# A change to a kernel

A Trainium2 kernel in Tile. Each change is traced through the code before it is run; then its result is given, and at the end why.

## The inputs

From the reference program:

~~~python
D_MODEL = 1024
BATCH = 1
SEQ = 512
DEPTH = 1
N_BRANCH = 4
BRANCH_WIDTH = 512
EPS = 1e-6
Q_BLOCK = 128
GM_GROUPS = 4
GM_CHUNK = 128
GM_GROUP_DIM = BRANCH_WIDTH // GM_GROUPS
DSA_HEADS = 4
DSA_HEAD_DIM = BRANCH_WIDTH // DSA_HEADS
DSA_LATENT = 128
IDX_HEADS = 4
IDX_DIM = 64
TOPK_MAX = 256
CONV_WIDTH = 3
FOX_HEADS = 4
FOX_HEAD_DIM = BRANCH_WIDTH // FOX_HEADS
W = BRANCH_WIDTH
IN_SPLITS = (
    W, W, W,
    W, DSA_LATENT, IDX_HEADS * IDX_DIM, IDX_DIM, IDX_HEADS, W,
    W, W, W, W,
    W, W, W, FOX_HEADS, W,
    N_BRANCH * D_MODEL,
)
IN_WIDTH = sum(IN_SPLITS)
kernel_name = "hybrid_parallel_gated_mixers"
_drawn_inputs = setup_inputs
def setup_inputs(seed: int = 0) -> dict:
    key = jax.random.key(seed)
    ks = jax.random.split(key, 16)
    f32 = jnp.float32
    nrm = lambda k, shp, sc: jax.random.normal(k, shp, f32) * sc
    return {
        'x': nrm(ks[0], (BATCH, SEQ, D_MODEL), 1.0),
        'norm_g': 1.0 + nrm(ks[1], (DEPTH, D_MODEL), 0.05),
        'w_in': nrm(ks[2], (DEPTH, D_MODEL, IN_WIDTH), D_MODEL ** -0.5),
        'gm_ln_g': 1.0 + nrm(ks[3], (DEPTH, W), 0.05),
        'gm_ln_b': nrm(ks[4], (DEPTH, W), 0.02),
        'gm_w_s': nrm(ks[5], (DEPTH, GM_GROUPS, GM_CHUNK, GM_CHUNK), GM_CHUNK ** -0.5),
        'gm_b_s': 1.0 + nrm(ks[6], (DEPTH, GM_GROUPS, GM_CHUNK), 0.1),
        'dsa_kv_g': 1.0 + nrm(ks[7], (DEPTH, DSA_LATENT), 0.05),
        'dsa_w_uk': nrm(ks[8], (DEPTH, DSA_HEADS, DSA_LATENT, DSA_HEAD_DIM), DSA_LATENT ** -0.5),
        'dsa_w_uv': nrm(ks[9], (DEPTH, DSA_HEADS, DSA_LATENT, DSA_HEAD_DIM), DSA_LATENT ** -0.5),
        'conv_w': nrm(ks[10], (DEPTH, CONV_WIDTH, W), CONV_WIDTH ** -0.5),
        'fox_b_f': jax.random.uniform(ks[11], (DEPTH, FOX_HEADS), f32, minval=1.0, maxval=4.0),
        'w_branch': nrm(ks[12], (DEPTH, N_BRANCH, W, D_MODEL), W ** -0.5),
        'w_out': nrm(ks[13], (DEPTH, D_MODEL, D_MODEL), 0.5 * D_MODEL ** -0.5),
        'final_g': 1.0 + nrm(ks[14], (D_MODEL,), 0.05),
    }
def setup_inputs(seed=0):
    import zlib
    import numpy as np
    out = dict(_drawn_inputs(seed))
    spreads = {}
    factors = {'gm_ln_g': 8.0, 'gm_ln_b': 51.332, 'gm_b_s': 3.536, 'dsa_kv_g': 8.0, 'fox_b_f': 29.088}
    for name, (base, spread) in spreads.items():
        noise = np.random.default_rng([zlib.crc32(name.encode()), seed]).standard_normal(out[name].shape)
        drawn = base * np.exp(spread * noise) if base else spread * noise
        out[name] = __import__('jax').numpy.asarray(drawn.astype(out[name].dtype))
    for name, factor in factors.items():
        out[name] = (out[name] * factor).astype(out[name].dtype)
    return out
~~~

## The kernel

This version passes the check below.

~~~python
from contextlib import ExitStack, contextmanager
import concourse.bass as bass
import concourse.tile as tile
from concourse import mybir
from concourse.masks import make_identity
from concourse._compat import with_exitstack
F32 = mybir.dt.float32
F32R = mybir.dt.float32r
AF = mybir.ActivationFunctionType
ALU = mybir.AluOpType
AX = mybir.AxisListType
EPS = 1e-6
BIG = 1e30
TAKEN = -3e38
P = 128
S = 512
D = 1024
W = 512
NT = S // P
NK = D // P
NH = 4
TOPK = 128
A_U, A_V, A_Z = 0, 512, 1024
B_Q, B_C, B_QI, B_KI, B_WI, B_Z = 1536, 2048, 2176, 2432, 2496, 2500
C_B, C_C, C_X, C_Z = 3012, 3524, 4036, 4548
D_Q, D_K, D_V, D_F, D_Z = 5060, 5572, 6084, 6596, 6600
GATES = 7112
@with_exitstack
def hybrid_kernel(ctx: ExitStack, tc, x, norm_g, w_in, gm_ln_g, gm_ln_b, gm_w_s, gm_b_s,
                  dsa_kv_g, dsa_w_uk, dsa_w_uv, conv_w, fox_b_f, w_branch, w_out, final_g, out):
    nc = tc.nc
    x, w_in, out = x[0], w_in[0], out[0]
    PSUM = bass.MemoryType.PSUM
    const = ctx.enter_context(tc.tile_pool(name="const", bufs=1))
    wpool = ctx.enter_context(tc.tile_pool(name="wpool", bufs=1))
    sb = ctx.enter_context(tc.tile_pool(name="sb", bufs=1))
    mm = ctx.enter_context(tc.tile_pool(name="mm", bufs=4, space=PSUM))
    at = ctx.enter_context(tc.tile_pool(name="at", bufs=4, space=PSUM))
    def big(name, dtype=F32R, shape=(P, 4, 512)):
        return sb.tile(list(shape), dtype, tag="big", name=name, bufs=8)
    def qk_tile(name, dtype=F32R, shape=(P, 4, 512)):
        return sb.tile(list(shape), dtype, tag="qk", name=name, bufs=2)
    def pt_tile(name, dtype=F32R, shape=(P, 4, 512)):
        return sb.tile(list(shape), dtype, tag="pt", name=name, bufs=2)
    def pair(name):
        return big(name + "h"), big(name + "l")
    def tmp(name, dtype=F32, cols=S):
        return sb.tile([P, cols], dtype, tag="tmp", name=name, bufs=9)
    def small(name, cols=1, bufs=4):
        return sb.tile([P, cols], F32, tag=name, name=name, bufs=bufs)
    def psum(name):
        return at.tile([P, S], F32, tag="at", name=name)
    def bcast_rows(src, n):
        return bass.AP(tensor=src.tensor, offset=src.offset, ap=[[0, P], [1, n]])
    weights_by = {"eng": nc.vector}
    def split(hi, lo, src, scale=None, eng=nc.vector):
        if scale is None:
            nc.scalar.activation(hi, src, AF.Copy)
            eng.tensor_tensor(lo, src, hi.bitcast(F32), op=ALU.subtract)
        else:
            nc.scalar.activation(hi, src, AF.Copy, scale=scale)
            nc.vector.scalar_tensor_tensor(lo, src, scale, hi.bitcast(F32),
                                           op0=ALU.mult, op1=ALU.subtract)
    def mm3(ps, lh, ll, rh, rl, start, stop):
        nc.tensor.matmul(ps, lh, rh, start=start, stop=False)
        nc.tensor.matmul(ps, lh, rl, start=False, stop=False)
        nc.tensor.matmul(ps, ll, rh, start=False, stop=stop)
    def rsqrt(dst, src, scale, n=1):
        v = small("rs_v", n) if n == 1 else small("rs_w", n, 1)
        nc.vector.tensor_scalar(v, src, scale, EPS, op0=ALU.mult, op1=ALU.add)
        nc.gpsimd.tensor_tensor(dst, v, negh[:, 0:n], op=ALU.pow)
    def raw_tile(shape, name):
        return wpool.tile(shape, F32, tag="raw", name=name, bufs=2)
    def load_w(col):
        raw = raw_tile([P, NK, 256], "raw")
        nc.sync.dma_start(raw, w_in[:, col:col + 256].rearrange("(k p) c -> p k c", p=P))
        return raw
    def wtiles(shape):
        return tuple(wpool.tile(shape, F32R, tag="w" + s, name="w" + s, bufs=4) for s in "hl")
    def unit(raw, s):
        wh, wl = wtiles([P, NK, P])
        split(wh, wl, raw[:, :, s * P:(s + 1) * P], eng=weights_by["eng"])
        return wh, wl
    def proj_fm(wu, m=P):
        wh, wl = wu
        ps = mm.tile([P, S], F32, tag="mm", name="ps_fm")
        for k in range(NK):
            nc.tensor.matmul(ps[:m], wh[:, k, :], hh[:, k, :], start=(k == 0), stop=False)
            nc.tensor.matmul(ps[:m], wh[:, k, :], hl[:, k, :], start=False, stop=False)
            if k == 4:
                point()
        for k in range(NK):
            nc.tensor.matmul(ps[:m], wl[:, k, :], hh[:, k, :], start=False, stop=(k == NK - 1))
        return ps
    def load_tm(w, half, cols):
        raw = raw_tile([P, 4, 512], "rawt")
        nc.sync.dma_start(raw, w[half * 512:(half + 1) * 512, cols].rearrange("(k p) c -> p k c", p=P))
        return raw
    def units_tm(w, cols):
        us = []
        for half in range(2):
            raw = load_tm(w, half, cols)
            for j in range(2):
                wh, wl = wtiles([P, 2, 512])
                split(wh, wl, raw[:, 2 * j:2 * j + 2, :])
                us.append((wh, wl))
        return us
    def term_tm(ps, ah, al, wh, wl, k):
        nc.tensor.matmul(ps, ah, wh, start=(k == 0), stop=False)
        nc.tensor.matmul(ps, ah, wl, start=False, stop=False)
        nc.tensor.matmul(ps, al, wh, start=False, stop=(k == NK - 1))
    order = mybir.DependencyInfo(mybir.DependencyClass.NoSync, mybir.DependencyReason.DATA)
    @contextmanager
    def in_order():
        code = nc.cur_bb.bb.instructions
        start, last = len(code), {}
        yield
        for i in code[start:]:
            if i.engine in (mybir.EngineType.PE, mybir.EngineType.DVE, mybir.EngineType.Activation):
                if i.engine in last:
                    tc.add_manual_dep(i, last[i.engine].name, order, reason="in_order")
                last[i.engine] = i
    topk_steps, attn_steps = [], []
    rate = {"topk": 0, "attn": 0}
    def step(q, n):
        while n > 0 and q:
            try:
                next(q[0])
                n -= 1
            except StopIteration:
                q.pop(0)
    def point():
        step(topk_steps, rate["topk"])
        step(attn_steps, rate["attn"])
    xts = [pt_tile("xt", F32, (P, 2, D)) for _ in range(2)]
    xs2 = [qk_tile("xs", F32, (P, 2, D)) for _ in range(2)]
    gB = big("gB", F32, (P, D))
    dvr = [raw_tile([P, 4, 512], "rawt") for _ in range(2)]
    dvw = [pair("dvw") for _ in range(2)]
    def load_x(t):
        nc.sync.dma_start(xts[t // 2][:, t % 2, :], x[t * P:(t + 1) * P, :])
    def load_dv(i):
        nc.sync.dma_start(dvr[i // 2][:, (i % 2) * 2:(i % 2) * 2 + 2, :],
                          w_in[i * 256:(i + 1) * 256, D_V:D_V + W].rearrange("(k p) c -> p k c", p=P))
    g1 = big("g1", F32, (1, D))
    load_x(0)
    nc.sync.dma_start(g1, norm_g)
    load_dv(0)
    load_x(1)
    load_dv(1)
    load_dv(2)
    load_dv(3)
    load_x(2)
    load_x(3)
    ident = const.tile([P, P], F32, name="ident")
    make_identity(nc, ident)
    negh = const.tile([P, 8], F32, name="negh")
    nc.vector.memset(negh, -0.5)
    nc.gpsimd.partition_broadcast(gB, g1)
    causal = const.tile([P, P], F32, name="causal")
    nc.gpsimd.memset(causal, 0.0)
    nc.gpsimd.affine_select(out=causal, in_=causal, compare_op=ALU.is_ge, fill=-BIG, base=0,
                            pattern=[[-1, P]], channel_multiplier=1)
    up = const.tile([P, S], F32R, name="up")
    hh = const.tile([P, NK, S], F32R, name="hh")
    hl = const.tile([P, NK, S], F32R, name="hl")
    def norm_x(t):
        xt = xts[t // 2][:, t % 2, :]
        xs = xs2[t // 2][:, t % 2, :]
        ss = small("ss")
        nc.scalar.activation(xs, xt, AF.Square, accum_out=ss)
        rs = small("rs")
        rsqrt(rs, ss, 1.0 / D)
        for half in range(2):
            hs = slice(half * 512, half * 512 + 512)
            nc.vector.scalar_tensor_tensor(xs[:, hs], xt[:, hs], rs, gB[:, hs],
                                           op0=ALU.mult, op1=ALU.mult)
        return xs
    def transposed_x(t, xs):
        for half in range(2):
            pt = at.tile([P, 4, P], F32, tag="at", name="pt")
            for j in range(4):
                k = half * 4 + j
                nc.tensor.transpose(pt[:, j, :], xs[:, k * P:(k + 1) * P], ident)
            split(hh[:, half * 4:half * 4 + 4, t * P:(t + 1) * P],
                  hl[:, half * 4:half * 4 + 4, t * P:(t + 1) * P], pt)
    def dv_split(i):
        js = slice((i % 2) * 2, (i % 2) * 2 + 2)
        wh, wl = dvw[i // 2]
        split(wh[:, js, :], wl[:, js, :], dvr[i // 2][:, js, :])
    ps_dv = [mm.tile([P, W], F32, tag="mm", name="ps_dv") for _ in range(NT)]
    def dv_product(t, i):
        ts_ = slice(t * P, (t + 1) * P)
        for k in (2 * i, 2 * i + 1):
            wh, wl = dvw[k // 4]
            term_tm(ps_dv[t], hh[:, k, ts_], hl[:, k, ts_], wh[:, k % 4, :], wl[:, k % 4, :], k)
    with in_order():
        warm = psum("warm")
        for _ in range(20):
            nc.tensor.transpose(warm[:, 0:P], ident, ident)
        xs = norm_x(0)
        dv_split(0)
        transposed_x(0, xs)
        xs = norm_x(1)
        dv_product(0, 0)
        dv_split(1)
        transposed_x(1, xs)
        dv_product(0, 1)
        dv_product(1, 0)
        dv_product(1, 1)
        dv_split(2)
        xs = norm_x(2)
        dv_split(3)
        dv_product(0, 2)
        dv_product(1, 2)
        transposed_x(2, xs)
        xs = norm_x(3)
        dv_product(0, 3)
        dv_product(1, 3)
        dv_product(2, 0)
        dv_product(2, 1)
        transposed_x(3, xs)
        dv_product(2, 2)
        dv_product(2, 3)
        for i in range(4):
            dv_product(3, i)
    vfh, vfl = pair("vf")
    for t in range(NT):
        split(vfh[:, t, :], vfl[:, t, :], ps_dv[t])
    upf = tmp("upf")
    nc.gpsimd.memset(upf, 1.0)
    nc.gpsimd.affine_select(out=upf, in_=upf, compare_op=ALU.is_ge, fill=0.0, base=0,
                            pattern=[[1, S]], channel_multiplier=-1)
    nc.vector.tensor_copy(up, upf)
    rows = tmp("rows", cols=P)[0:13, :]
    nc.sync.dma_start(rows[0:12, :], conv_w[0].rearrange("j (t p) -> (j t) p", p=P))
    nc.sync.dma_start(rows[12:13, :], dsa_kv_g)
    bfB = const.tile([P, NH], F32, name="bfB")
    nc.sync.dma_start(bfB, bcast_rows(fox_b_f, NH))
    gmp = big("gmp", F32)
    lgB, lbB, bsB, gw = (gmp[:, i, :] for i in range(4))
    nc.sync.dma_start(lgB, bcast_rows(gm_ln_g, W))
    nc.sync.dma_start(lbB, bcast_rows(gm_ln_b, W))
    nc.sync.dma_start(bsB, bcast_rows(gm_b_s, W))
    nc.sync.dma_start(gw.rearrange("t (g s) -> t g s", s=P), gm_w_s[0].rearrange("g t s -> t g s"))
    rawc = raw_tile([P, NK, P], "rawc")
    nc.sync.dma_start(rawc, w_in[:, B_C:B_C + P].rearrange("(k p) c -> p k c", p=P))
    rawi = raw_tile([P, NK, 72], "rawi")
    for c0, n, src in ((0, 68, B_KI), (68, 4, D_F)):
        nc.sync.dma_start(rawi[:, :, c0:c0 + n],
                          w_in[:, src:src + n].rearrange("(k p) c -> p k c", p=P))
    ps_c = proj_fm(unit(rawc, 0))
    wh, wl = wtiles([P, NK, 72])
    split(wh, wl, rawi)
    ps_i = proj_fm((wh, wl), 72)
    kq = [big("kq", shape=(P, 4, S)) for _ in range(2)]
    wf = tmp("wf")
    nc.vector.tensor_copy(wf[64:72, :], ps_i[64:72, :])
    kf = tmp("kf")
    nc.vector.tensor_copy(kf[0:64], ps_i[0:64])
    nc.sync.dma_start(kf[64:128], kf[0:64])
    kih, khl = kq[0][:, 0, :], kq[0][:, 1, :]
    nc.scalar.activation(kih, kf, AF.Copy)
    nc.scalar.activation(khl[0:64], kf[0:64], AF.Copy)
    nc.vector.tensor_tensor(khl[64:128], kf[64:128], kih[64:128].bitcast(F32), op=ALU.subtract)
    rawq = load_w(B_QI)
    qis = []
    for u in range(2):
        ps = proj_fm(unit(rawq, u))
        qf, qs = tmp("qf"), tmp("qs")
        nc.scalar.activation(qf, ps, AF.Copy)
        nc.sync.dma_start(qs[0:64], qf[64:128])
        nc.sync.dma_start(qs[64:128], qf[0:64])
        even, odd, low = (kq[(2 + 3 * u + i) // 4][:, (2 + 3 * u + i) % 4, :] for i in range(3))
        for dst, own, other in ((even, slice(0, 64), slice(64, 128)), (odd, slice(64, 128), slice(0, 64))):
            nc.scalar.activation(dst[own], qf[own], AF.Copy)
            nc.scalar.activation(dst[other], qs[other], AF.Copy)
            nc.vector.tensor_tensor(low[own], qf[own], dst[own].bitcast(F32), op=ALU.subtract)
        qis += [(even, low), (odd, low)]
        if u == 0:
            sp = psum("sp")
            rp = psum("rp")
            nc.tensor.transpose(rp[:, 0:13], rows, ident[0:13, 0:13])
            for t in range(NT):
                nc.tensor.transpose(sp[:, 8 * t:8 * t + 8], wf[64:72, t * P:(t + 1) * P],
                                    ident[64:72, 64:72])
            prm = const.tile([P, 45], F32, name="prm")
            nc.vector.tensor_copy(prm[:, 0:32], sp[:, 0:32])
            nc.vector.tensor_copy(prm[:, 32:45], rp[:, 0:13])
            wif = prm[:, 0:32].rearrange("p (t c) -> p t c", c=8)
            kvg = prm[:, 44:45]
            sq = tmp("sq")
            nc.scalar.activation(sq, ps_c, AF.Square)
            sqh, sql = (tmp("sq" + s, F32R) for s in "hl")
            split(sqh, sql, sq)
            ms = psum("ms")
            for t in range(NT):
                ts_ = slice(t * P, (t + 1) * P)
                nc.tensor.matmul(ms[:, 2 * t:2 * t + 2], sqh[:, ts_], up[:, P:P + 2],
                                 start=True, stop=False)
                nc.tensor.matmul(ms[:, 2 * t:2 * t + 2], sql[:, ts_], up[:, P:P + 2],
                                 start=False, stop=True)
            rc = small("rc", 2 * NT, 1)
            rsqrt(rc, ms[:, 0:2 * NT], 1.0 / P, 2 * NT)
        else:
            dg = sb.tile([P, NT, P], F32, tag="tmp", name="dg", bufs=9)
            nc.vector.tensor_tensor(dg, ident[:, None, :].to_broadcast([P, NT, P]),
                                    rc[:, 0::2, None].to_broadcast([P, NT, P]), op=ALU.mult)
            dgh, dgl = (tmp("dg" + s, F32R) for s in "hl")
            split(dgh, dgl, dg.rearrange("p t c -> p (t c)"))
            rb_ = psum("rb")
            nc.tensor.matmul(rb_, up[:, P:2 * P], dgh, start=True, stop=False)
            nc.tensor.matmul(rb_, up[:, P:2 * P], dgl, start=False, stop=True)
            cn = tmp("cn")
            nc.scalar.activation(cn, ps_c, AF.Copy)
            nc.vector.tensor_tensor(cn, rb_, cn, op=ALU.mult)
            cth = const.tile([P, S], F32R, name="cth")
            ctl = const.tile([P, S], F32R, name="ctl")
            split(cth, ctl, cn, kvg)
    def flat16(tl):
        return tl.rearrange("p t h -> p (t h)")
    fl = const.tile([P, NT, NH], F32, name="fl")
    nc.vector.tensor_tensor(fl, wif[:, :, 4:8], bfB[:, None, :].to_broadcast([P, NT, NH]), op=ALU.add)
    f16 = flat16(fl)
    na, e_, u_, d_, z_, l_, ls = (const.tile([P, 16], F32, name="ls%d" % i) for i in range(7))
    nc.vector.scalar_tensor_tensor(na, f16, -1.0, f16, op0=ALU.mult, op1=ALU.min)
    nc.scalar.activation(e_, na, AF.Exp)
    nc.vector.tensor_scalar(u_, e_, 1.0, None, op0=ALU.add)
    nc.scalar.activation(l_, u_, AF.Ln)
    nc.vector.tensor_scalar(d_, u_, 1.0, None, op0=ALU.subtract)
    nc.vector.tensor_scalar(z_, d_, 0.0, None, op0=ALU.is_equal)
    nc.vector.tensor_tensor(d_, d_, z_, op=ALU.add)
    nc.vector.reciprocal(d_, d_)
    nc.vector.tensor_tensor(d_, d_, e_, op=ALU.mult)
    nc.vector.tensor_tensor(l_, l_, d_, op=ALU.mult)
    nc.vector.tensor_tensor(z_, z_, e_, op=ALU.mult)
    nc.vector.tensor_tensor(l_, l_, z_, op=ALU.add)
    nc.vector.scalar_tensor_tensor(ls, f16, 0.0, l_, op0=ALU.min, op1=ALU.subtract)
    lsh = const.tile([P, NT, NH], F32R, name="lsh")
    lsl = const.tile([P, NT, NH], F32R, name="lsl")
    split(flat16(lsh), flat16(lsl), ls)
    cq = const.tile([P, NT, NH], F32, name="cq")
    nb = {}
    def cumulate():
        ps = psum("cum")
        for j in range(NT):
            for n, part in enumerate((lsh, lsl)):
                nc.tensor.matmul(ps[0:NH, j * P:], part[:, j, :], up[:, 0:S - j * P],
                                 start=(j == 0 and n == 0), stop=(j == NT - 1 and n == 1))
        cum = tmp("cum")[0:NH, :]
        nc.scalar.activation(cum, ps[0:NH, :], AF.Copy, scale=-1.0)
        yield
        ps = psum("cq")
        for t in range(NT):
            nc.tensor.transpose(ps[:, NH * t:NH * t + NH], cum[:, t * P:(t + 1) * P],
                                ident[0:NH, 0:NH])
        nc.scalar.activation(flat16(cq), ps[:, 0:16], AF.Copy, scale=-1.0)
        nb["rows"] = cum
    def neg_cum(h):
        row = tmp("row")[0:1, :]
        nc.sync.dma_start(row, nb["rows"][h:h + 1, :])
        nb[h] = tmp("nb")
        nc.gpsimd.partition_broadcast(nb[h], row)
    msk = {0: causal}
    def scores_topk():
        scs = {}
        for i in range(1, NT):
            n = (i + 1) * P
            sc = const.tile([P, n], F32, name="sc%d" % i)
            scs[i] = sc
            for h in range(NH):
                both, low = qis[h]
                pp = slice((h % 2) * 64, (h % 2) * 64 + 64)
                qs_ = slice(i * P, (i + 1) * P)
                ps = psum("dots")
                nc.tensor.matmul(ps[:, :n], both[:, qs_], khl[:, :n], start=True, stop=False)
                nc.tensor.matmul(ps[:, :n], low[pp, qs_], kih[pp, :n], start=False, stop=True)
                r = tmp("relu")
                nc.scalar.activation(r[:, :n], ps[:, :n], AF.Relu, scale=0.0625)
                w = wif[:, i, h:h + 1]
                if h == 0:
                    nc.vector.tensor_scalar(sc, r[:, :n], w, None, op0=ALU.mult)
                else:
                    nc.vector.scalar_tensor_tensor(sc, r[:, :n], w, sc, op0=ALU.mult, op1=ALU.add)
                yield
            nc.gpsimd.affine_select(out=sc[:, i * P:], in_=sc[:, i * P:], compare_op=ALU.is_ge,
                                    fill=-BIG, base=0, pattern=[[-1, P]], channel_multiplier=1)
        for r in range(TOPK // 8):
            for i in range(1, NT):
                m8 = sb.tile([P, 8], F32, tag="m8%d" % i, name="m8", bufs=2)
                nc.vector.max(out=m8, in_=scs[i])
                nc.vector.match_replace(out=scs[i], in_to_replace=m8, in_values=scs[i],
                                        imm_value=TAKEN)
                if i != 2:
                    yield
        for i in range(1, NT):
            nc.vector.tensor_scalar(scs[i], scs[i], -2e38, -BIG, op0=ALU.is_gt, op1=ALU.mult)
            msk[i] = scs[i]
        yield
    def attention(qks, vh, vl, o, fox, lag=3):
        jobs = [(h, i) for h in range(NH) for i in range(NT)]
        ls, pts = {}, {}
        def logits(h, i):
            qh, ql, kh, kl = (qks[h][:, j, :] for j in range(4))
            n = (i + 1) * P
            qs = slice(i * P, n)
            ps = psum("lg")
            mm3(ps[:, :n], qh[:, qs], ql[:, qs], kh[:, :n], kl[:, :n], True, True)
            l = tmp("l")
            if fox:
                nc.vector.scalar_tensor_tensor(l[:, :n], ps[:, :n], cq[:, i, h:h + 1],
                                               nb[h][:, :n], op0=ALU.add, op1=ALU.add)
                nc.vector.tensor_tensor(l[:, qs], l[:, qs], causal, op=ALU.add)
            else:
                nc.vector.tensor_tensor(l[:, :n], ps[:, :n], msk[i], op=ALU.add)
            nm = small("nm")
            nc.vector.tensor_reduce(nm, l[:, :n], axis=AX.X, op=ALU.max, negate=True)
            se = small("se")
            nc.scalar.activation(l[:, :n], l[:, :n], AF.Exp, bias=nm, accum_out=se)
            ri = small("ri")
            nc.vector.reciprocal(ri, se)
            nc.scalar.activation(l[:, :n], l[:, :n], AF.Copy, scale=ri)
            ls[h, i] = l
        def transposed(h, i):
            n = (i + 1) * P
            qs = slice(i * P, n)
            if i == 0:
                pts[h] = (pt_tile("pth"), pt_tile("ptl"))
            l = ls.pop((h, i))
            ps = psum("pt_ps")
            for j in range(i + 1):
                nc.tensor.transpose(ps[:, j * P:(j + 1) * P], l[:, j * P:(j + 1) * P], ident)
            split(pts[h][0][:, 0:i + 1, qs], pts[h][1][:, 0:i + 1, qs],
                  ps[:, :n].rearrange("p (j q) -> p j q", q=P))
        def values(h):
            pth, ptl = pts.pop(h)
            ps = psum("po")
            hs = slice(h * P, (h + 1) * P)
            for j in range(NT):
                js = slice(j * P, S)
                mm3(ps[:, js], vh[:, j, hs], vl[:, j, hs], pth[:, j, js], ptl[:, j, js],
                    j == 0, j == NT - 1)
            nc.scalar.activation(o[:, h, :], ps, AF.Copy)
        for s in range(len(jobs) + lag + 1):
            if s < len(jobs):
                while jobs[s][0] not in qks:
                    yield
                logits(*jobs[s])
            if 0 <= s - lag < len(jobs):
                transposed(*jobs[s - lag])
            if s > lag and jobs[s - lag - 1][1] == NT - 1:
                values(jobs[s - lag - 1][0])
            yield
    scale = float(P) ** -0.5
    of = big("of", F32)
    fqk, dqk = {}, {}
    def fox_qk(hp):
        rq = load_w(D_Q + hp * 256)
        rk = load_w(D_K + hp * 256)
        for s in range(2):
            h = 2 * hp + s
            neg_cum(h)
            qk = qk_tile("qk")
            ps = proj_fm(unit(rq, s))
            split(qk[:, 0, :], qk[:, 1, :], ps, scale)
            point()
            ps = proj_fm(unit(rk, s))
            split(qk[:, 2, :], qk[:, 3, :], ps)
            fqk[h] = qk
            point()
    topk_steps.append(cumulate())
    topk_steps.append(scores_topk())
    rate["topk"] = 1
    gps = at.tile([P, NH, P], F32, tag="at", name="gps")
    for g in range(NH):
        nc.tensor.transpose(gps[:, g, :], gw[:, g * P:(g + 1) * P], ident)
    gwt = sb.tile([P, NH, P], F32, tag="tmp", name="gwt", bufs=9)
    nc.vector.tensor_copy(gwt, gps)
    nc.gpsimd.affine_select(out=gwt, in_=gwt, compare_op=ALU.is_ge, fill=0.0, base=0,
                            pattern=[[0, NH], [1, P]], channel_multiplier=-1)
    gws = big("gws", shape=(P, NH, 2, P))
    gwh, gwl = gws[:, :, 0, :], gws[:, :, 1, :]
    split(gwh, gwl, gwt)
    vah, val = pair("va")
    us = units_tm(w_in, slice(A_V, A_V + W))
    for t in range(NT):
        ps = mm.tile([P, W], F32, tag="mm", name="ps_va")
        ts_ = slice(t * P, (t + 1) * P)
        for k in range(NK):
            wh, wl = us[k // 2]
            term_tm(ps, hh[:, k, ts_], hl[:, k, ts_], wh[:, k % 2, :], wl[:, k % 2, :], k)
        st = small("st", 6)
        nc.vector.bn_stats(out=st, in_=ps)
        mv = small("mv", 2)
        nc.vector.bn_aggr(out=mv, in_=st)
        rs = small("rs")
        rsqrt(rs, mv[:, 1:2], 1.0)
        vn = tmp("vn")
        nc.vector.tensor_scalar(vn, ps, mv[:, 0:1], rs, op0=ALU.subtract, op1=ALU.mult)
        nc.gpsimd.tensor_tensor(vn, vn, lgB, op=ALU.mult)
        nc.gpsimd.tensor_tensor(vn, vn, lbB, op=ALU.add)
        split(vah[:, t, :], val[:, t, :], vn)
        step(topk_steps, 4)
    oa = big("oa", F32)
    def mixed(cp):
        ru = load_w(A_U + cp * 256)
        for s in range(2):
            g = 2 * cp + s
            ps = proj_fm(unit(ru, s))
            gs = slice(g * P, (g + 1) * P)
            t1 = sb.tile([P, NT, P], F32, tag="tmp", name="t1", bufs=9)
            for c2 in range(0, NT, 2):
                mx = at.tile([P, 2, 2, P], F32, tag="at", name="mx")
                for c in range(2):
                    nc.tensor.matmul(mx[:, c], vah[:, c2 + c, gs], gws[:, g], start=True, stop=False)
                    nc.tensor.matmul(mx[:, c, 0, :], val[:, c2 + c, gs], gwh[:, g, :],
                                     start=False, stop=True)
                tc_ = t1[:, c2:c2 + 2, :]
                nc.vector.tensor_tensor(tc_, mx[:, :, 0, :], bsB[:, None, gs].to_broadcast([P, 2, P]),
                                        op=ALU.add)
                nc.vector.tensor_tensor(tc_, mx[:, :, 1, :], tc_, op=ALU.add)
            nc.vector.tensor_tensor(oa[:, g, :], ps, t1.rearrange("p c t -> p (c t)"), op=ALU.mult)
            point()
    weights_by["eng"] = nc.gpsimd
    fox_qk(0)
    rate["attn"] = 1
    attn_steps.append(attention(fqk, vfh, vfl, of, True))
    fox_qk(1)
    mixed(0)
    mixed(1)
    par = big("par")
    for i, src in enumerate((dsa_w_uk, dsa_w_uv)):
        u = tmp("u")
        nc.gpsimd.dma_start(u.rearrange("l (h d) -> l h d", d=P), src[0].rearrange("h l d -> l h d"))
        split(par[:, 2 * i, :], par[:, 2 * i + 1, :], u)
    def dsa_qk(hp):
        rq = load_w(B_Q + hp * 256)
        for s in range(2):
            h = 2 * hp + s
            qk = qk_tile("qk")
            ps = proj_fm(unit(rq, s))
            split(qk[:, 0, :], qk[:, 1, :], ps, scale)
            kp = psum("kd_ps")
            hs = slice(h * P, (h + 1) * P)
            mm3(kp, par[:, 0, hs], par[:, 1, hs], cth, ctl, True, True)
            split(qk[:, 2, :], qk[:, 3, :], kp)
            dqk[h] = qk
            point()
    dsa_qk(0)
    step(attn_steps, 100)
    vdh, vdl = pair("vd")
    for t in range(NT):
        ps = psum("vd_ps")
        ts_ = slice(t * P, (t + 1) * P)
        mm3(ps, cth[:, ts_], ctl[:, ts_], par[:, 2, :], par[:, 3, :], True, True)
        split(vdh[:, t, :], vdl[:, t, :], ps)
    step(topk_steps, 100)
    od = big("od", F32)
    attn_steps.append(attention(dqk, vdh, vdl, od, False))
    oc = big("oc", F32)
    def conv(cp):
        rc = load_w(C_C + cp * 256)
        rx = load_w(C_X + cp * 256)
        ccs, cvs = [], []
        for s in range(2):
            ps = proj_fm(unit(rc, s))
            cc = tmp("cc")
            nc.scalar.activation(cc, ps, AF.Copy)
            ccs.append(cc)
            point()
        for s in range(2):
            ct = 2 * cp + s
            ps = proj_fm(unit(rx, s))
            y = ccs[s]
            nc.vector.tensor_tensor(y, ps, y, op=ALU.mult)
            cv = tmp("cv")
            pc = prm[:, 32:44]
            nc.gpsimd.tensor_scalar(cv, y, pc[:, 8 + ct:9 + ct], 1.0, op0=ALU.mult, op1=ALU.mult)
            for j in (1, 0):
                d = 2 - j
                nc.vector.scalar_tensor_tensor(cv[:, d:], y[:, :S - d],
                                               pc[:, 4 * j + ct:4 * j + ct + 1], cv[:, d:],
                                               op0=ALU.mult, op1=ALU.add)
            cvs.append(cv)
            point()
        rb = load_w(C_B + cp * 256)
        for s in range(2):
            ps = proj_fm(unit(rb, s))
            nc.vector.tensor_tensor(oc[:, 2 * cp + s, :], ps, cvs[s], op=ALU.mult)
            point()
    conv(0)
    dsa_qk(1)
    conv(1)
    step(attn_steps, 100)
    weights_by["eng"] = nc.vector
    def gated(col, o):
        y = pair("y")
        for cp in range(2):
            rz = load_w(col + cp * 256)
            for s in range(2):
                ct = 2 * cp + s
                ps = proj_fm(unit(rz, s))
                sg = tmp("sg")
                nc.scalar.activation(sg, ps, AF.Sigmoid)
                nc.gpsimd.tensor_tensor(sg, sg, o[:, ct, :], op=ALU.mult)
                v = tmp("y")
                nc.vector.tensor_tensor(v, ps, sg, op=ALU.mult)
                split(y[0][:, ct, :], y[1][:, ct, :], v)
        return y
    accs = []
    def merge(n, y, first, last):
        yh, yl = y
        pend = []
        def product():
            sg, bh, bl, s, dt = pend.pop()
            pb = psum("pb")
            cs_ = slice(s * P, (s + 1) * P)
            for k in range(NH):
                nc.tensor.matmul(pb, bh[:, k, cs_], yh[:, k, :], start=(k == 0), stop=False)
                nc.tensor.matmul(pb, bh[:, k, cs_], yl[:, k, :], start=False, stop=False)
            for k in range(NH):
                nc.tensor.matmul(pb, bl[:, k, cs_], yh[:, k, :], start=False, stop=(k == NH - 1))
            acc = accs[dt // 4][:, dt % 4, :]
            if first:
                nc.vector.tensor_tensor(acc, pb, sg, op=ALU.mult)
            else:
                nc.vector.tensor_tensor(sg, pb, sg, op=ALU.mult)
                nc.gpsimd.tensor_tensor(acc, acc, sg, op=ALU.add)
            if last is not None:
                mh, ml = last[dt // 4]
                split(mh[:, dt % 4, :], ml[:, dt % 4, :], acc)
        for dq in range(2):
            rb = raw_tile([P, NH, 512], "rawb")
            nc.sync.dma_start(rb, w_branch[0, n, :, dq * 512:(dq + 1) * 512]
                              .rearrange("(k p) c -> p k c", p=P))
            if first:
                accs.append(big("acc", F32))
            for dp in range(2):
                rg = load_w(GATES + n * D + (2 * dq + dp) * 256)
                bh, bl = wtiles([P, NH, 256])
                split(bh, bl, rb[:, :, dp * 256:(dp + 1) * 256])
                for s in range(2):
                    ps = proj_fm(unit(rg, s))
                    sg = tmp("sg")
                    nc.scalar.activation(sg, ps, AF.Sigmoid)
                    if pend:
                        product()
                    pend.append((sg, bh, bl, s, 4 * dq + 2 * dp + s))
        product()
    merge(2, gated(C_Z, oc), True, None)
    merge(0, gated(A_Z, oa), False, None)
    merge(3, gated(D_Z, of), False, None)
    y1 = gated(B_Z, od)
    mrg = [pair("m") for _ in range(2)]
    merge(1, y1, False, mrg)
    sq = const.tile([P, NT, 3], F32, name="sqs")
    xo = [big("xo", F32, (P, 2, D)) for _ in range(2)]
    for half in range(2):
        cs_ = slice(half * 512, (half + 1) * 512)
        us = units_tm(w_out[0], cs_)
        xr = raw_tile([P, NT, 512], "xr")
        nc.sync.dma_start(xr, x[:, cs_].rearrange("(t p) c -> p t c", p=P))
        def contrib(ps, t, k, c):
            wh, wl = us[k // 2]
            mh, ml = mrg[k // 4]
            ts_ = slice(t * P, (t + 1) * P)
            term_tm(ps[:, c], mh[:, k % 4, ts_], ml[:, k % 4, ts_], wh[:, k % 2, c], wl[:, k % 2, c], k)
        if half == 0:
            fgB = pt_tile("fgB", F32, (P, D))
            nc.gpsimd.dma_start(fgB, bcast_rows(final_g, D))
        def finish(ps, t, part, c):
            z = xo[t // 2][:, t % 2, half * 512 + c.start:half * 512 + c.stop]
            y = tmp("y")[:, c]
            nc.vector.tensor_tensor(y, ps[:, c], xr[:, t, c], op=ALU.add)
            junk = tmp("junk")[:, c]
            nc.scalar.activation(junk, y, AF.Square, accum_out=sq[:, t, part:part + 1])
            nc.vector.tensor_tensor(z, y, fgB[:, half * 512 + c.start:half * 512 + c.stop],
                                    op=ALU.mult)
        if half == 0:
            pss = [mm.tile([P, S], F32, tag="mm", name="ps_o") for _ in range(NT)]
            for k in range(NK):
                for t in range(NT):
                    contrib(pss[t], t, k, slice(0, 512))
            for t in range(NT):
                finish(pss[t], t, 0, slice(0, 512))
        else:
            for t in range(NT):
                parts = [slice(0, 512)] if t < NT - 1 else [slice(0, 256), slice(256, 512)]
                for n, c in enumerate(parts):
                    ps = mm.tile([P, S], F32, tag="mm", name="ps_o")
                    for k in range(NK):
                        contrib(ps, t, k, c)
                    finish(ps, t, 1 + n, c)
                    ss = small("ss")
                    nc.vector.tensor_tensor(ss, sq[:, t, n:n + 1] if n == 0 else ss0, sq[:, t, n + 1:n + 2],
                                            op=ALU.add)
                    ss0 = ss
                rs = small("rs")
                rsqrt(rs, ss, 1.0 / D)
                z = xo[t // 2][:, t % 2, :]
                rows = slice(t * P, (t + 1) * P)
                o0, o1 = tmp("o0"), tmp("o1")
                nc.scalar.activation(o0, z[:, 0:512], AF.Copy, scale=rs)
                nc.vector.tensor_scalar(o1, z[:, 512:], rs, None, op0=ALU.mult)
                nc.scalar.dma_start(out[rows, 0:512], o0)
                nc.sync.dma_start(out[rows, 512:], o1)
_INS = ['x', 'norm_g', 'w_in', 'gm_ln_g', 'gm_ln_b', 'gm_w_s', 'gm_b_s', 'dsa_kv_g', 'dsa_w_uk',
        'dsa_w_uv', 'conv_w', 'fox_b_f', 'w_branch', 'w_out', 'final_g']
_OUTS = [((1, 512, 1024), 'float32')]
def kernel(**inputs):
    import numpy as _np
    import concourse.bacc as _bacc
    import concourse.tile as _tile
    from concourse import mybir as _mybir
    from concourse.bass_utils import run_bass_kernel_spmd as _run
    nc = _bacc.Bacc("TRN2", target_bir_lowering=False, num_devices=1)
    arrays, args = {}, []
    for name in _INS:
        a = _np.ascontiguousarray(inputs[name])
        arrays[f"in_{name}_dram"] = a
        args.append(nc.dram_tensor(f"in_{name}_dram", a.shape, _mybir.dt.from_np(a.dtype), kind="ExternalInput").ap())
    for i, (shape, dtype) in enumerate(_OUTS):
        dt = _mybir.dt.from_np(_np.dtype(dtype))
        args.append(nc.dram_tensor(f"out_{i}_dram", shape, dt, kind="ExternalOutput").ap())
    with _tile.TileContext(nc, schedule_with_timeline_sim=True) as tc:
        hybrid_kernel(tc, *args)
    r = _run(nc, [arrays], core_ids=[0])
    got = tuple(r.results[0][f"out_{i}_dram"] for i in range(len(_OUTS)))
    return got[0]
~~~

## The check

Each version is built for the chip and then run in the instruction-level simulator with its race detector on. The run must end, and the outputs must be finite and agree with the reference within bounds. A version can fail by a data race, a semaphore race, a deadlock, NaN or inf, wrong values, a read of memory that it has not written, or a refusal by the build. The simulator fills memory that was never written with NaN and refuses most reads of bytes that still belong to an earlier tile. Tile gives a tile its slot at its first write; tiles of one tag take their slots in the order in which the code first writes them, while other ready work may be reordered; a deadlock over slots is found when the kernel is built.

## Change 1, to the kernel above

~~~diff
--- before.py
+++ after.py
@@ -143,7 +143,9 @@
         nc.sync.dma_start(dvr[i // 2][:, (i % 2) * 2:(i % 2) * 2 + 2, :],
                           w_in[i * 256:(i + 1) * 256, D_V:D_V + W].rearrange("(k p) c -> p k c", p=P))
     g1 = big("g1", F32, (1, D))
-    load_x(0)
+    for half in range(2):
+        hs = slice(half * 512, half * 512 + 512)
+        nc.sync.dma_start(xts[0][:, 0, hs], x[0:P, hs])
     nc.sync.dma_start(g1, norm_g)
     load_dv(0)
     load_x(1)
@@ -168,7 +170,14 @@
         xt = xts[t // 2][:, t % 2, :]
         xs = xs2[t // 2][:, t % 2, :]
         ss = small("ss")
-        nc.scalar.activation(xs, xt, AF.Square, accum_out=ss)
+        if t == 0:
+            s2 = small("mv", 2)
+            for half in range(2):
+                hs = slice(half * 512, half * 512 + 512)
+                nc.scalar.activation(xs[:, hs], xt[:, hs], AF.Square, accum_out=s2[:, half:half + 1])
+            nc.vector.tensor_tensor(ss, s2[:, 0:1], s2[:, 1:2], op=ALU.add)
+        else:
+            nc.scalar.activation(xs, xt, AF.Square, accum_out=ss)
         rs = small("rs")
         rsqrt(rs, ss, 1.0 / D)
         for half in range(2):
@@ -201,11 +210,11 @@
         xs = norm_x(0)
         dv_split(0)
         transposed_x(0, xs)
-        xs = norm_x(1)
         dv_product(0, 0)
         dv_split(1)
+        xs = norm_x(1)
+        dv_product(0, 1)
         transposed_x(1, xs)
-        dv_product(0, 1)
         dv_product(1, 0)
         dv_product(1, 1)
         dv_split(2)
~~~

### Trace

1. The diff, hunk by hunk.
- Hunk 1: `load_x(0)` becomes two DMAs, each writing `xts[0][:, 0, hs]` for hs = 0:512 and 512:1024 from `x[0:P, hs]`. Tag "pt", slot of `xts[0]`.
- Hunk 2: in `norm_x`, for t = 0 the Square activation becomes two half activations with `accum_out` into columns 0 and 1 of a new `s2 = small("mv", 2)`, then a VectorE add into `ss`. Tag "mv", shape [128, 2] F32, bufs 4.
- Hunk 3: inside `in_order()`, `xs = norm_x(1)` moves after `dv_product(0, 0)` and `dv_split(1)`, and `dv_product(0, 1)` moves before `transposed_x(1, xs)`.

2. Hunk 1, coverage and names. `x` was rebound by `x, w_in, out = x[0], w_in[0], out[0]`, so `x` is [512, 1024] and `x[0:P, hs]` is [128, 512]. The destination is `xts[0][:, 0, hs]`, partitions 128, 512 F32. Half 0 gives elements 0..511, half 1 gives 512..1023; together they are exactly what `load_x(0)` wrote, `xts[0][:, 0, :]`. The variable `hs` at function level: is it captured by a closure that needs another value? `norm_x`, `values` and `dsa_qk` each assign their own `hs`, so it is local there. `half` at function level is later rebound by `for half in range(2)` near the end, and `finish` reads that one after rebinding; `norm_x`, `transposed_x` and `units_tm` loop over their own local `half`. Closed.

3. Hunk 1, slot order. First writes under tag "pt": `xts[0]` by the first half DMA, then `xts[1]` by `load_x(2)`. The order is unchanged. The "big" tag has `g1` written after; `gB` is allocated earlier in code but written later by `partition_broadcast`. That order was there before and does not change. DMAs in separate instructions to disjoint columns of one tile need no order between them; readers in each half depend on the matching writes.

4. Hunk 2, tag "mv". Default tag for `small` is the name: `tag=name`. The later use is `mv = small("mv", 2)`, shape [P, 2] F32, bufs 4. The new tile has the same shape and the same bufs, so the tag grows by nothing. Five tiles in total go through 4 slots: `s2` first, then four `mv` for t = 0..3 in the va loop. The fifth, `mv` for t = 3, takes `s2`'s slot, or another that is free. `s2` is last read by the add in `norm_x(0)`, long before. Can a deadlock arise? The release depends on that VectorE add, which depends only on the two activations, which depend on the two x loads. No cycle.

5. Hunk 2, the values. `accum_out=s2[:, half:half+1]` writes the sum along the free dim of squares of 512 elements; is it a fresh sum or added to old contents? The passing code uses one accumulator output per activation into tiles never initialised, such as `ss` and `se`, and `sq[:, t, part:part+1]`, whose results must be finite; and the ScalarE tables page of the Trainium skill states that the accumulator output adds the fp32 results along the free dim. An `accum_out` into a column of a larger tile is the form `finish` uses with `sq[:, t, part:part + 1]`. Sum of halves equals the full sum up to fp32 rounding. `tensor_tensor(ss, s2[:, 0:1], s2[:, 1:2], op=ALU.add)` is three [128, 1] F32 SBUF operands, both inputs starting at partition 0, so the same quadrant. `ss` receives its first write there, before `rsqrt` reads it through `tensor_scalar(v, src, ...)` with scale 1/1024. Both columns of `s2` are written before the read. The `else` branch is unchanged for t = 1..3.

6. Hunk 2, `xs` as destination. The activations write Square into `xs[:, 0:512]` and `xs[:, 512:1024]`; then `scalar_tensor_tensor(xs[:, hs], xt[:, hs], rs, gB[:, hs])` overwrites them. Every byte of `xs` is written by both passes as before, and Tile tracks the WAW. The `ss` tag: four tiles here, then `ss` tiles at the end; order t = 0, 1, 2, 3 of first writes stays. `rs` likewise.

7. The same-engine reading of an accumulator: VectorE reads `s2` written by ScalarE, so a cross-engine wait, supplied by Tile. The `ss` written by VectorE and read by the next VectorE instruction is a same-engine dependency; the VectorE page of the Trainium skill warns that a following op may read a [P,1] stale without a semaphore. Tile tracks the RAW and generates all semaphores, as for `v` chains like `fl`→`na`→`u_`. Closed.

8. Hunk 3, program order and liveness. New order:
- `xs = norm_x(0)`, `dv_split(0)`, `transposed_x(0, xs)`,
- `dv_product(0, 0)`, `dv_split(1)`, `xs = norm_x(1)`,
- `dv_product(0, 1)`, `transposed_x(1, xs)`, `dv_product(1, 0)`, `dv_product(1, 1)`.
Does `dv_product(0, 0)` have inputs? It reads `hh[:, 0..1, 0:128]`, written by `transposed_x(0)`, and `dvw[0]` js 0:2, written by `dv_split(0)`. `dv_product(0, 1)` reads k = 2, 3: `dvw[0]` js 2:4, written by `dv_split(1)`, traced earlier; and `hh` t = 0, all k written. `dv_product(1, 0)` reads `hh` columns 128:256, written by `transposed_x(1, xs)`, just before. `xs` passed to it is from `norm_x(1)`. All reads follow writes.

9. Hunk 3, PSUM groups. `ps_dv[0]`: `start=(k == 0)` at dv_product(0,0), then k = 2, 3, then 4, 5 and 6, 7; stop at k = 7. The order for t = 0 is i = 0, 1, 2, 3 as before. `ps_dv` are four mm tiles, 4 slots, each its own bank (512 F32 = 2 KiB), so `first_mm` clearing stays in its bank. First writes in order 0, 1, 2, 3. The `at` tiles are separate banks: `warm` plus two `pt` for each t, with 4 slots; their order is unchanged.

10. Hunk 3, cycles through `in_order` edges. On ScalarE: Squares(0) two, split hi for dv 0, hi for transposed_x(0) two, dv_split(1) hi, Square(1), transposed hi. `dv_split(1)` waits for `load_dv(1)`, queued after `load_x(1)`; neither waits on compute, as "raw" has two slots for the two `dvr` and "qk"/"pt" are first use. VectorE: the add, `tensor_scalar`, two stt for t = 0, then the los. `rsqrt`'s pow is on GpSimd, needing `negh`; GpSimd is not in the chained engines. TensorE: `transposed_x(0)`, product(0,0), product(0,1), transposed_x(1). Product(0,1) waits for `dv_split(1)`, which waits on nothing of TensorE later. Every edge points backward in code order, so no cycle. The add is traced inside `in_order`, chained between VectorE neighbours whose work also precedes it.

11. Weighing. No step leads to a fault. The riskiest new access is the reuse of tag "mv" by `s2`; it closes with the matching shape and bufs of `mv = small("mv", 2)` and the last read in `nc.vector.tensor_tensor(ss, s2[:, 0:1], s2[:, 1:2], op=ALU.add)`. A pass is forecast; the change alters fp32 rounding of one sum only.

Verdict before the run: it passes the check (chance of passing: 96 in 100).

### Result

The version passed the check.

## Why change 1 passed

A near version was refused by the build:

~~~text
ValueError: Not enough space for pool "sb" with 115.375 kb per partition, max_allocated=0 in MemoryType.SB. There was 115.34375 kb per partition left
  Pool allocated at kernel.py:36
  line 735, in kernel: hybrid_kernel(tc, *args)
~~~

From that version to this one:

~~~diff
--- before.py
+++ after.py
@@ -172,5 +172,5 @@
         ss = small("ss")
         if t == 0:
-            s2 = small("s2", 2)
+            s2 = small("mv", 2)
             for half in range(2):
                 hs = slice(half * 512, half * 512 + 512)
~~~

The place closest to breaking is the space of pool "sb". It is `bufs=1` at pool level, but each tag carries its own `bufs`. "big" takes 8 x 8 KiB, "qk" and "pt" 2 x 8 KiB each, "tmp" 9 x 2 KiB: 114 KiB. With each small slot rounded up to 32 bytes, the tags `rs_v`, `ss`, `rs`, `st`, `mv`, `nm`, `se`, `ri` take 8 x 128 bytes, `rs_w` and `rc` 64, and the three m8 tags 192: 1280 bytes, so 115.25 KiB in all.

The near version wrote `s2 = small("s2", 2)`. Since `small` uses `tag=name`, this is a new tag with 4 slots of 32 bytes: 128 bytes more, 115.375 KiB, the very figure in the message, against 115.34375 left. It missed by 32 bytes. The line `s2 = small("mv", 2)` joins a tag that already has 4 slots of two F32 columns, so the pool does not grow and 96 bytes stay free.

Sharing is sound because `s2` is last read by the add into `ss`, long before the four `mv` tiles of the va loop are written. The rule that a tag shares its slots is borne out by the two builds, which differ only in the name that `tag=name` passes on; the 32-byte rounding is fitted by the message. A build refusal reaches no chip.

The trace in hindsight. The forecast was right. Step 4 decided it: same shape, same `bufs`, "so the tag grows by nothing", and no cycle over the slots. It formed no space total, and did not see that a new tag would have been refused.

Step 7 is false in an aside: "`v` chains like `fl`→`na`→`u_`". `u_` reads `e_`, which ScalarE writes by Exp, so that is no VectorE-to-VectorE pair; and `v` is read by GpSimd. Step 10 is false in its last sentence: the add is the first VectorE instruction traced inside `in_order`, so it has no VectorE neighbour before it and is chained only to the `tensor_scalar` that follows; the finding of no cycle stands.

The pass settles, in the simulator, the split accumulators, the moved products and the slot order. No step rested on left-out lines.

To carry over. When a change adds a small tile to a nearly full SBUF pool, check whether its name opens a new tag: here even two columns cost 128 bytes over 4 slots and exceeded the space by 32, while joining an existing tag of the same shape cost nothing.
